# A change to a kernel

A Trainium2 kernel in raw Bass. Each change is traced through the code before it is run; then its result is given, and at the end why.

## The inputs

From the reference program:

~~~python
D_MODEL = 1024
BATCH = 1
SEQ = 512
DEPTH = 1
CHUNK = 64
A_HEADS = D_MODEL // 128
A_HEAD_DIM = 64
A_LEFT_CHUNKS = 8
A_BAND = A_LEFT_CHUNKS + 1
A_MAX_REL = 128
B_HEADS = D_MODEL // 128
B_Q_LORA = D_MODEL // 4
B_KV_LORA = D_MODEL // 8
B_NOPE = 64
B_ROPE = 32
B_V_DIM = 64
B_QK_DIM = B_NOPE + B_ROPE
ROPE_THETA = 10000.0
Q_BLOCK = 128
A_WIDTH = A_HEADS * A_HEAD_DIM
B_WIDTH = B_HEADS * B_V_DIM
D_MIX = A_WIDTH + B_WIDTH
IN_COLS = 3 * A_WIDTH + B_Q_LORA + B_KV_LORA + B_ROPE
D_FF = ((8 * D_MODEL // 3 + 127) // 128) * 128
EPS = 1e-6
NEG_INF = -1e30
CONV_WIDTH = D_MODEL // 2
RWKV_WIDTH = D_MODEL - CONV_WIDTH
RWKV_HEAD = 64
RWKV_HEADS = RWKV_WIDTH // RWKV_HEAD
CONV_K = 31
DECAY_LORA = 64
A_LORA = 64
GATE_LORA = 160
D_FF_2 = 2816
FFN_CONV_K = 3
N_RWKV_IN = 3 * RWKV_WIDTH + DECAY_LORA + A_LORA + GATE_LORA
N_IN = 2 * CONV_WIDTH + N_RWKV_IN
RMS_EPS = 1e-6
LN_EPS = 1e-5
LNX_EPS = 64e-5
_drawn_inputs = setup_inputs
def setup_inputs(seed=0):
    out = dict(first_inputs(seed))
    for name, value in second_inputs(seed + 1).items():
        if name != "x":
            out[name + "_2"] = value
    return out
def setup_inputs(seed=0):
    import zlib
    import numpy as np
    out = dict(_drawn_inputs(seed))
    spreads = {}
    factors = {'mix_norm': 4.59,
     'a_q_norm': 8.0,
     'a_k_norm': 8.0,
     'b_q_lat_norm': 8.0,
     'b_kv_lat_norm': 7.97,
     'b_q_nope_norm': 8.0,
     'b_q_rope_norm': 8.0,
     'b_k_nope_norm': 8.0,
     'b_k_rope_norm': 8.0,
     'ffn2_norm': 2.696,
     'mix_pre_g_2': 2.737,
     'mix_post_g_2': 3.769,
     'conv_dw_b_2': 7.093,
     'conv_ln_g_2': 15.96,
     'conv_ln_b_2': 37.096,
     'w2_2': 5.873,
     'k_k_2': 39.82,
     'k_a_2': 3.992,
     'lnx_g_2': 18.68,
     'lnx_b_2': 50.85,
     'ffn_pre_g_2': 2.869,
     'ffn_post_g_2': 4.144,
     'ffn_dw_b_2': 7.506}
    for name, (base, spread) in spreads.items():
        noise = np.random.default_rng([zlib.crc32(name.encode()), seed]).standard_normal(out[name].shape)
        drawn = base * np.exp(spread * noise) if base else spread * noise
        out[name] = __import__('jax').numpy.asarray(drawn.astype(out[name].dtype))
    for name, factor in factors.items():
        out[name] = (out[name] * factor).astype(out[name].dtype)
    return out
~~~

## The kernel

This version passes the check below. Parts that the changes do not touch are left out, as marked.

~~~python
from contextlib import ExitStack
import numpy as np
import concourse.bass as bass
from concourse import mybir
P = 128
T = 512
NT = T // P
D = 1024
KD = D // P
DFF = 2816
KF = DFF // P
CH = 64
NC = T // CH
RING = 4
SLAB = KD * P
DOWN_CUT = [(0, 8), (8, 16), (16, 22)]
CONV_K = 31
# ... lines 18 to 25 left out
SLABS = [("gu1", 2 * KF), ("down1", 24), ("in1", 16), ("uq", 2), ("ukv", 1), ("out1", 8),
# ... lines 27 to 33 left out
SLAB_AT, N_SLABS = starts(SLABS)
# ... lines 35 to 83 left out
def build(nc, x_in, slabs, ada_in, vec_in, both_in, block1_in, block2_in, rope_in, relb_in, lora_in, g2b_in,
          y_out):
    ctx = ExitStack()
    with ctx:
        base = -(-nc.sbuf_base // 64) * 64
        cursor = [base]
        def place(name, cols, dt=F32, offset=None):
            if offset is None:
                offset = cursor[0]
                cursor[0] += -(-4 * cols // 32) * 32
            return nc.alloc_sbuf_tensor_at(name, [P, cols], dt, offset=offset)
        def tiles(t, n, w=T):
            return t[:, 0:n * w].rearrange("p (n w) -> p n w", n=n)
        xT_t = place("xT", KD * T)
        h_at = cursor[0]
# ... lines 99 to 112 left out
        tmp = tiles(tmp_t, 6)
        act_hi, act_lo = tiles(acth_t, KF), tiles(actl_t, KF)
        def slot(name, at, n, dt=F32, w=T):
            assert at * T + n * w <= 2 * KF * T, name
            return tiles(place(name, n * w, dt, offset=arena + 4 * T * at), n, w)
# ... lines 118 to 120 left out
        cq_hi, cq_lo = slot("cq_hi", 26, 2, F32R), slot("cq_lo", 28, 2, F32R)
        ckv_hi, ckv_lo = slot("ckv_hi", 30, 1, F32R), slot("ckv_lo", 31, 1, F32R)
        rope, vb, relb = slot("rope", 32, 2), slot("vb", 34, 4), slot("relb", 38, 2)
# ... lines 124 to 140 stand in the diff
        def vec(k, j=0, n=1):
            return vec_t[:, VEC_AT[k] + j:VEC_AT[k] + j + n]
        def const(k):
            for t, at, cols in ((both_t, BOTH_AT, BOTH_COLS), (block1_t, BLOCK1_AT, BLOCK1_COLS),
                                (block2_t, BLOCK2_AT, BLOCK2_COLS)):
                if k in at:
                    return t[:, at[k]:at[k] + dict(cols)[k]]
# ... lines 148 to 152 left out
        n_std, n_rs = small_t[:, 0:4], small_t[:, 4:8]
# ... lines 154 to 156 left out
        rk_rs, d_end, omka = small_t[:, 200:216], small_t[:, 216:232], small_t[:, 232:236]
        sems = {}
        def S(name):
            if name not in sems:
                sems[name] = ctx.enter_context(nc.semaphore(name))
            return sems[name]
        def chunk(m, e, g, c):
            return m[CH * e:CH * e + CH, g, CH * c:CH * c + CH]
# ... lines 165 to 168 left out
        block = ctx.enter_context(nc.Block())
# ... lines 170 to 201 left out
        def _(pe):
            mm = nc.tensor.matmul
# ... lines 204 to 207 left out
            def product(out, n, r, act_h, act_l, ks=range(KD), first=0, start=True, stop=True, wait_k=None):
                pe.wait_ge(S("w_split"), n + 1)
                for i, k in enumerate(ks):
# ... lines 211 to 215 left out
                    last = passes(out, hi, lo, act_h[:, first + k, :], act_l[:, first + k, :], a, b)
# ... lines 217 to 222 left out
            def stat(out, square, mask, start, width):
                for t in range(NT):
                    last = mm(out[:, width * t:width * t + width], square[:, P * t:P * t + P], mask,
                              start=start and t == 0, stop=True, skip_group_check=True)
                return last
            def spread(out, cols, heads):
                w = P // heads
                for t in range(NT):
                    for e in range(heads):
                        c = cols[:, heads * t + e:heads * t + e + 1].to_broadcast([P, w])
                        if heads == 1:
                            last = nc.tensor.transpose(out[:, P * t:P * t + P], c, ident)
                        else:
                            last = mm(out[w * e:w * e + w, P * t:P * t + P], c, ident, start=True, stop=True,
                                      skip_group_check=True)
                return last
# ... lines 239 to 390 left out
            def turn(s):
# ... lines 392 to 394 left out
                for kt in range(s % NT + 1):
                    last = nc.tensor.transpose(bank[3 + s % 2][:, P * kt:P * kt + P], prob[:, s % 3, P * kt:P * kt + P], ident)
                last.then_inc(S("turned"), 1)
            def values(h):
# ... lines 399 to 402 left out
                for kt in range(NT):
                    last = mm(bank[5 + (h // 2) % 2][CH * (h % 2):CH * (h % 2) + CH, P * kt:T],
# ... lines 405 to 431 left out
            def project(m):
                if m >= 4:
                    pe.wait_ge(S("in2_raw"), m - 3 if m <= 18 else 16 + (m - 19) // 2)
                product(bank[m % 4], at + m, (at + m) % RING, h_hi, h_lo, wait_k=after_norm("mixpre") if m == 0 else None)\
                    .then_inc(S("slab_done"), 1)
            made = []
            def made_in(pairs, name, g, half, bk=None, cs=range(NC)):
                out = bank[len(made) % 6]
                if len(made) >= 6:
                    before, value = made[-6]
                    pe.wait_ge(S("rk_" + before), value)
                made.append((name, 2 * half + g + 1))
                for i, (lhs, rhs, skip) in enumerate(pairs):
                    for c in range(NC):
                        if c < skip:
                            continue
                        for e in range(2):
                            r = const("eye64")[CH * e:CH * e + CH, :] if rhs is None else chunk(rhs, e, g, c)
                            last = mm(out[CH * e:CH * e + CH, CH * c:CH * c + CH], chunk(lhs, e, g, c), r,
                                      start=i == 0 and c == 0, stop=i == len(pairs) - 1, skip_group_check=True)
# ... lines 452 to 501 stand in the diff
                    made_in([(mP, mQ, 0)], "q1", g, half)
                    made_in([(mQ, mP, 0)], "p1", g, half)
# ... lines 504 to 510 left out
                for g in range(2):
# ... lines 512 to 515 left out
                    made_in([(mP, mQ, 0)], "q3", g, half)
                for g in range(2):
# ... lines 518 to 523 stand in the diff
                        made_in([(mR, None, 0)], f"rt{lvl}", g, half)
                        made_in([(off, mR, 0)], f"y{lvl}", g, half)
                    for g in range(2):
# ... lines 527 to 532 stand in the diff
                    ready("tq", g, half)
                    made_in([(mMT, tokV, 0)], "x", g, half)
                    made_in([(mR, tokQ, 0)], "w", g, half)
                for g in range(2):
# ... lines 537 to 539 left out
                    made_in([(mW, tokB, 0)], "g", g, half)
                for g in range(2):
# ... lines 542 to 552 stand in the diff
                        for e in range(2):
                            last = mm(bank[6 + g][CH * e:CH * e + CH, CH * c:CH * c + CH], chunk(mG, e, g, c),
                                      chunk(src, e, g, 0 if c == 1 else c), start=True, stop=True, skip_group_check=True)
                        last.then_inc(S(f"rk_step{g}"), 1)
# ... lines 557 to 565 stand in the diff
                    v = 2 * half + g + 1
                    pe.wait_ge(S("rk_dsq"), v)
                    stat(bank[7], tmp[:, g, :], const("head2"), True, 2).then_inc(S("rk_dst"), 1)
# ... lines 569 to 575 stand in the diff
                made.append(("y", 2 * half + g + 1))
                for c in range(NC):
                    for e in range(2):
                        o = out[CH * e:CH * e + CH, CH * c:CH * c + CH]
# ... lines 580 to 586 stand in the diff
            def made_plain(name, lhs, rhs, g, half):
                out = bank[len(made) % 6]
                before, value = made[-6]
# ... lines 590 to 618 stand in the diff
            at = SLAB_AT["up"]
            def up_pair(i, u, wait_k=None):
                for m in range(2):
                    n = 2 * u + m
                    pe.wait_ge(S("taps"), i * 4 + (n + 1))
                    product(bank[n], i * 4 + (at + n), (at + n) % RING, h_hi, h_lo,
                            wait_k=wait_k if m == 0 else None).then_inc(S("slab_done"), 1)
# ... lines 626 to 632 left out
        def _(act):
# ... lines 634 to 701 left out
            def softmax(s):
                h, q = divmod(s, NT)
                L = P * (q + 1)
# ... lines 705 to 709 left out
                src = prob[:, s % 3, 0:L] if h < 8 else bank[s % 3][:, 0:L]
# ... lines 711 to 749 left out
            def raw_in(m):
                act.wait_ge(S("slab_done"), SLAB_AT["in2"] + m + 1)
                if m >= 2:
                    act.wait_ge(S("in2_shifted"), m - 1)
                else:
                    act.wait_ge(S("shift_zero"), 1)
                f(shift[:, m % 2, 4:516], bank[m % 4][:, :], ACT.Copy).then_inc(S("in2_raw"), 1)
            moved = [0]
            def move(name, dst, g, half, n_before, scale=1.0):
                n = MADE * half + n_before
                act.wait_ge(S("rk_mm"), n + 1)
                f(dst[:, g, :], bank[n % 6][:, :], ACT.Copy, scale=scale).then_inc(S("rk_" + name), 1)
            def head_std(stat_name, v, done, eps, scale):
# ... lines 763 to 769 stand in the diff
                        act.wait_ge(S("lora_mm"), 3 * G + i + 1)
                        src = bank[4 + (3 * G + i) % 2][:, :]
# ... lines 772 to 795 stand in the diff
                    move("q1", mQ, g, half, 18 + 2 * g)
                    move("p1", mP, g, half, 18 + 2 * g + 1)
                for g in range(2):
                    act.wait_ge(S("rk_mm"), MADE * half + 22 + 3 * g + 3)
                    move("q2", mQ, g, half, 22 + 3 * g + 1)
                    move("p2", mP, g, half, 22 + 3 * g + 2)
# ... lines 802 to 807 stand in the diff
                        act.wait_ge(S("rk_" + ("r3" if lvl == 1 else "r4")), 2 * half + g + 1)
# ... lines 809 to 814 stand in the diff
                n += 4
                for g in range(2):
# ... lines 817 to 820 left out
                for g in range(2):
                    move("d", mQ, g, half, n + 2 + g)
# ... lines 823 to 851 stand in the diff
            norm_squares("mixpost", mid_a, lambda j: act.wait_ge(S("mid_a"), j + 1))
            norm_squares("ffnpre", xT, lambda j: act.wait_ge(S("norm_lo"), 8 * 5 + j + 1))
            norm_hi("ffnpre")
            with act.Fori(0, KF // 2) as i:
                for u in range(2):
                    act.wait_ge(S("up_product"), i * 2 + (u + 1))
                    for m in range(2):
                        n = 2 * u + m
                        act.wait_ge(S("slab_done"), i * 4 + (SLAB_AT["up"] + n + 1))
                        w2 = vec_t[:, bass.ds(i * 12 + (VEC_AT["ffn_dw_w"] + 3 * n + 2), 1)]
                        b = vec_t[:, bass.ds(i * 4 + (VEC_AT["ffn_dw_b"] + n), 1)]
                        f(tmp[:, n, :], bank[n][:, :], ACT.Identity, bias=b, scale=w2).then_inc(S("tap2"), 1)
                    act.wait_ge(S("taps"), i * 4 + (4 + 2 * u + 1))
                    f(tmp[:, 2 * u, :], tmp[:, 2 * u, :], ACT.Silu).then_inc(S("up_silu"), 1)
            norm_squares("ffnpost", mid_h, lambda j: act.wait_ge(S("mid_h"), j + 1))
        @block.vector
        def _(dve):
            v = nc.vector
            step = [0]
            def link(ins):
                step[0] += 1
                ins.then_inc(S("vector_step"), 1)
                dve.wait_ge(S("vector_step"), step[0])
# ... lines 875 to 956 left out
            def apply(dst, gain, scale=None):
                r = applied[0]
                dve.wait_ge(S("hd_spread"), r + 1)
                ins = v.scalar_tensor_tensor(out=dst, in0=dst, scalar=gain, in1=bank[6 if r % 2 == 0 else 4][:, :],
# ... lines 961 to 1086 left out
            v.memset(tmp_t[:, 2 * T + 516:2 * T + 520], 0.0).then_inc(S("shift_zero"), 1)
            link(v.tensor_scalar(omka, vec("k_a", 0, 4), -1.0, 1.0, ALU.mult, ALU.add))
            def shifted(m, dst, rows_=slice(0, P)):
                raw = shift[:, m % 2, :]
                dve.wait_ge(S("in2_raw"), m + 1)
                link(v.tensor_tensor(dst, raw[rows_, 3:515], raw[rows_, 4:516], ALU.subtract))
                v.scalar_tensor_tensor(out=dst, in0=dst, scalar=vec("mu", m)[rows_, :], in1=raw[rows_, 4:516],
                                       op0=ALU.mult, op1=ALU.add).then_inc(S("in2_shifted"), 1)
            def move(name, half, n_before, g, ins):
                n = MADE * half + n_before
                dve.wait_ge(S("rk_mm"), n + 1)
# ... lines 1098 to 1136 stand in the diff
                    move("p0", half, 8 + 5 * g, g, lambda b: masked(mP, b, "np0", g))
                    dve.wait_ge(S("rk_p0"), n0 + g + 1)
                    v.tensor_tensor(rows(mR, g), rows(mP, g), every_chunk(const("eye64")), ALU.add).then_inc(S("rk_r0"), 1)
                    n = MADE * half + 8 + 5 * g + 1
                    dve.wait_ge(S("rk_mm"), n + 1)
                    masked(mO1, bank[n % 6], "off32", g)
                    masked(mO2, bank[n % 6], "off64", g)
                    masked(mQ, bank[n % 6], "nq0", g).then_inc(S("rk_q0"), 1)
# ... lines 1145 to 1167 stand in the diff
                         lambda b: v.tensor_tensor(rows(mG, g), b[:, :].rearrange("p (c t) -> p c t", c=NC),
                                                   every_chunk(const("eye64")), ALU.add))
                n += 4
                for g in range(2):
                    de = d_end[:, 8 * g:8 * g + 8].unsqueeze(2).to_broadcast([P, NC, CH])
# ... lines 1173 to 1180 stand in the diff
                        dve.wait_ge(S("rk_hd"), n0 + g + 1)
# ... lines 1182 to 1188 stand in the diff
                    dve.wait_ge(S("rk_dstd"), G + 1)
                    v.reciprocal(r, r).then_inc(S("rk_drs"), 1)
                    dve.wait_ge(S("rk_dspread"), G + 1)
                    link(v.scalar_tensor_tensor(out=mP[:, g, :], in0=mQ[:, g, :], scalar=vec("lnx_g", G), in1=bank[6][:, :],
# ... lines 1193 to 1237 stand in the diff
                dve.wait_ge(S("slab_done"), SLAB_AT["out2"] + m + 1)
                sum_squares("mixpost", m - 1)
                v.tensor_copy(mid_a[:, m, :], bank[m % 4][:, :]).then_inc(S("mid_a"), 1)
            norm_add("mixpost", mid_a, "ffnpre")
            norm_split("ffnpre", gs["ffnpre"])
            with dve.Fori(0, KF // 2) as i:
                for u in range(2):
                    for m in range(2):
# ... lines 1246 to 1248 left out
                        v.scalar_tensor_tensor(out=tmp[:, n, 1:T], in0=bank[n][:, 0:T - 1], scalar=w[1], in1=tmp[:, n, 1:T],
                                               op0=ALU.mult, op1=ALU.add).then_inc(S("tap1"), 1)
# ... lines 1251 to 1268 left out
def _layout(inp):
# ... lines 1270 to 1294 left out
    for half in range(2):
# ... lines 1296 to 1329 left out
    lora = np.stack([np.concatenate([w["w2_2"], w["a2_2"]], 0), w["g2_2"][:P]], 1)
# ... lines 1331 to 1347 left out
~~~

## The check

Each version is built for the chip and then run in the instruction-level simulator with its race detector on. The run must end, and the outputs must be finite and agree with the reference within bounds. A version can fail by a data race, a semaphore race, a deadlock, NaN or inf, wrong values, a read of memory that it has not written, or a refusal by the build. The simulator fills memory that was never written with NaN and refuses most reads of bytes that still belong to an earlier tile.

## Change 1, to the kernel above

~~~diff
--- before.py
+++ after.py
@@ -124,17 +124,20 @@
         adaw = slot("adaw", 40, 2, w=SLAB)
         probT = slot("probT", 23, 8)
         prob = slot("prob", 31, 3)
-        rk_r, rk_k, rk_v, rk_w, rk_a, rk_g = (slot("rk_" + n, 2 * i, 2) for i, n in enumerate("rkvwag"))
-        tokV, tokK, tokB, tokQ = (slot("tok_" + n, 12 + 2 * i, 2) for i, n in enumerate("vkbq"))
-        mMT, mMR, mAR = (slot("m_" + n, 20 + 2 * i, 2) for i, n in enumerate(("mt", "mr", "ar")))
-        mP, mQ, mR, mO1, mO2 = (slot("m_" + n, 26 + 2 * i, 2) for i, n in enumerate(("p", "q", "r", "o1", "o2")))
-        rk_b, y_keep = slot("rk_b", 36, 2), slot("y_keep", 38, 2)
-        lora, lora_act = slot("lora", 40, 2), slot("lora_act", 42, 2)
-        mW, mX, mZ, mS = rk_k, rk_w, rk_a, rk_v
+        conv_in, conv_out, conv_gate = slot("conv_in", 0, 4, w=T + 32), slot("conv_out", 5, 4), slot("conv_gate", 9, 1)
+        rk_r, rk_k, rk_v = (slot("rk_" + n, 10 + 4 * i, 4) for i, n in enumerate("rkv"))
+        rk_w, rk_a, rk_g = (slot("rk_" + n, 22 + 2 * i, 2) for i, n in enumerate("wag"))
+        mP, mQ, mR, mO1, mO2 = (slot("m_" + n, 28 + 2 * i, 2) for i, n in enumerate(("p", "q", "r", "o1", "o2")))
+        rk_b, lora, lora_act = slot("rk_b", 38, 2), slot("lora", 40, 2), slot("lora_act", 42, 2)
+        tokV, tokK, tokB, tokQ, mMT, mMR, mAR = (
+            tiles(place("h_" + n, 2 * T, offset=h_at + 8 * T * i), 2)
+            for i, n in enumerate(("tok_v", "tok_k", "tok_b", "tok_q", "mt", "mr", "ar")))
+        mX, mZ = rk_w, rk_a
         mG, mHD = mO1, mO2
         g2b, lora_act2 = g2b_t, tmp[:, 5, :]
         shift = tmp_t[:, 2 * T:2 * T + 2 * 516].rearrange("p (n w) -> p n w", n=2)
-        conv_in, conv_out, conv_gate = slot("conv_in", 0, 4, w=T + 32), slot("conv_out", 5, 4), slot("conv_gate", 9, 2)
+        def of_half(m, half):
+            return m[:, 2 * half:2 * half + 2, :]
         mid_a = slot("mid_a", 0, KD)
         mid_h = tiles(place("mid_h", KD * T, offset=h_at), KD)
         bank = [ctx.enter_context(nc.psum_tensor(f"bank{i}", [P, T], F32))[:, :] for i in range(8)]
@@ -452,50 +455,55 @@
                 return last.then_inc(S("rk_mm"), 1)
             def ready(name, g, half):
                 pe.wait_ge(S("rk_" + name), 2 * half + g + 1)
-            def recurrence(half):
-                for g in range(2):
-                    G = 2 * half + g
+            def lora_products(half):
+                for n in range(6 * half, 6 * half + 6):
+                    G, i = divmod(n, 3)
                     fs = slice(P * G, P * G + P)
-                    for i in range(3):
-                        n = 3 * G + i
-                        if n == 0:
-                            pe.wait_ge(S("lora_in"), 48)
-                            pe.wait_ge(S("lora_act"), 3)
-                        if n >= 2:
-                            pe.wait_ge(S("lora_out"), n - 1)
-                        out = bank[4 + n % 2]
-                        if i < 2:
-                            r = slice(CH * i, CH * i + CH)
-                            mm(out[:, :], lora[r, 0, fs], lora_act[r, 0, :], start=True, stop=True).then_inc(S("lora_mm"), 1)
-                        else:
-                            mm(out[:, :], lora[:, 1, fs], lora_act[:, 1, :], start=True, stop=False)
-                            mm(out[:, :], g2b[0:32, fs], lora_act2[0:32, :], start=False, stop=True).then_inc(S("lora_mm"), 1)
+                    if n == 0:
+                        pe.wait_ge(S("lora_in"), 48)
+                        pe.wait_ge(S("lora_act"), 3)
+                    if n >= 2:
+                        pe.wait_ge(S("lora_out"), n - 1)
+                    out = bank[4 + n % 2]
+                    if i < 2:
+                        r = slice(CH * i, CH * i + CH)
+                        mm(out[:, :], lora[r, 0, fs], lora_act[r, 0, :], start=True, stop=True).then_inc(S("lora_mm"), 1)
+                    else:
+                        mm(out[:, :], lora[:, 1, fs], lora_act[:, 1, :], start=True, stop=False)
+                        mm(out[:, :], g2b[0:32, fs], lora_act2[0:32, :], start=False, stop=True).then_inc(S("lora_mm"), 1)
+            def key_norms(half):
                 for g in range(2):
                     v = 2 * half + g + 1
                     pe.wait_ge(S("rk_ksq"), v)
                     if v > 1:
-                        pe.wait_ge(S("rk_rsd"), v - 1)
+                        pe.wait_ge(S("rk_rsd" if g else "rk_dstd"), v - 1)
                     stat(bank[7], tmp[:, g, :], const("head2"), True, 2).then_inc(S("rk_kst"), 1)
-                for g in range(2):
-                    v = 2 * half + g + 1
-                    pe.wait_ge(S("rk_krs"), 2 * half + 2)
-                    spread(bank[6], rk_rs[:, 8 * g:8 * g + 8], 2).then_inc(S("rk_kspread"), 1)
-                    pe.wait_ge(S("rk_bz"), v)
-                    mm(bank[7][:, :], const("block"), mR[:, g, :], start=True, stop=True).then_inc(S("rk_bsum"), 1)
-                    pe.wait_ge(S("rk_bonus"), v)
-                for g in range(2):
-                    pe.wait_ge(S("lora_out"), 6 * half + 6)
+            def key_spread(half, g):
+                v = 2 * half + g + 1
+                pe.wait_ge(S("rk_krs"), 2 * half + 2)
+                if v > 1:
+                    pe.wait_ge(S("rk_bonus"), v - 1)
+                pe.wait_ge(S("rk_rsd"), 2 * half + 2)
+                spread(bank[6], rk_rs[:, 8 * g:8 * g + 8], 2).then_inc(S("rk_kspread"), 1)
+                pe.wait_ge(S("rk_bz"), v)
+                mm(bank[7][:, :], const("block"), mR[:, g, :], start=True, stop=True).then_inc(S("rk_bsum"), 1)
+            def recurrence(half):
+                r_, k_, v_ = (of_half(m, half) for m in (rk_r, rk_k, rk_v))
+                mW, mS = k_, v_
+                for g in range(2):
+                    pe.wait_ge(S("in2_shifted"), 9 + 6 * half)
+                    made_in([(v_, None, 0)], "tv", g, half)
+                for g in range(2):
                     ready("factors", g, half)
-                    made_in([(rk_v, None, 0)], "tv", g, half)
-                    made_in([(rk_k, None, 0)], "tk", g, half)
+                    made_in([(k_, None, 0)], "tk", g, half)
                     made_in([(rk_a, None, 0)], "tb", g, half)
                     made_in([(rk_w, None, 0)], "tq", g, half)
                 for g in range(2):
                     made_in([(rk_a, rk_w, 0)], "p0", g, half)
                     made_in([(rk_w, rk_a, 0)], "q0", g, half)
-                    made_in([(rk_k, rk_w, 0)], "mt", g, half)
-                    made_in([(rk_a, rk_r, 0)], "ar", g, half)
-                    made_in([(rk_k, rk_r, 0)], "mr", g, half)
+                    made_in([(k_, rk_w, 0)], "mt", g, half)
+                    made_in([(rk_a, r_, 0)], "ar", g, half)
+                    made_in([(k_, r_, 0)], "mr", g, half)
                 for g in range(2):
                     ready("p0", g, half)
                     ready("q0", g, half)
@@ -518,6 +526,8 @@
                     ready("r2", g, half)
                     ready("q3", g, half)
                     made_in([(mQ, mR, 0)], "r3", g, half)
+                if half:
+                    conv_mean()
                 for lvl, off in ((1, mO1), (2, mO2)):
                     for g in range(2):
                         ready("r3" if lvl == 1 else "r4", g, half)
@@ -527,6 +537,8 @@
                         ready(f"rt{lvl}", g, half)
                         ready(f"y{lvl}", g, half)
                         made_in([(mP, mQ, 0)], "r4" if lvl == 1 else "r5", g, half)
+                    if half and lvl == 1:
+                        conv_stats()
                 for g in range(2):
                     ready("mt", g, half)
                     ready("r5", g, half)
@@ -542,11 +554,15 @@
                     ready("z", g, half)
                     made_in([(tokK, tokV, 0), (tokB, mZ, 0)], "hd", g, half)
                     made_in([(mW, mAR, 0)], "rho", g, half)
+                if half:
+                    conv_spread()
                 for c in range(1, NC - 1):
                     for g in range(2):
                         if c == 1:
                             ready("hd", g, half)
                             ready("g", g, half)
+                            if half:
+                                pe.wait_ge(S("conv_t"), 4)
                         else:
                             pe.wait_ge(S(f"rk_state{g}"), (NC - 2) * half + c - 1)
                         src = mHD if c == 1 else mS
@@ -557,9 +573,8 @@
                 for g in range(2):
                     pe.wait_ge(S(f"rk_state{g}"), (NC - 2) * (half + 1))
                     ready("rho", g, half)
-                    made_y(g, half)
-                for g in range(2):
-                    v = 2 * half + g + 1
+                    made_y(g, half, r_, mS)
+                for g in range(2):
                     ready("y", g, half)
                     made_plain("d", const("center"), mP, g, half)
                 for g in range(2):
@@ -569,7 +584,7 @@
                     pe.wait_ge(S("rk_drs"), v)
                     spread(bank[6], rk_rs[:, 8 * g:8 * g + 8], 2).then_inc(S("rk_dspread"), 1)
                     pe.wait_ge(S("rk_out"), v)
-            def made_y(g, half):
+            def made_y(g, half, r_, mS):
                 out = bank[len(made) % 6]
                 before, value = made[-6]
                 pe.wait_ge(S("rk_" + before), value)
@@ -580,7 +595,7 @@
                         mm(o, chunk(tokV, e, g, c), chunk(mMR, e, g, c), start=c == 0, stop=False, skip_group_check=True)
                         if c:
                             s = mHD if c == 1 else mS
-                            mm(o, chunk(s, e, g, 0 if c == 1 else c), chunk(rk_r, e, g, c), start=False, stop=False,
+                            mm(o, chunk(s, e, g, 0 if c == 1 else c), chunk(r_, e, g, c), start=False, stop=False,
                                skip_group_check=True)
                         last = mm(o, chunk(mZ, e, g, c), chunk(mAR, e, g, c), start=False, stop=True, skip_group_check=True)
                 last.then_inc(S("rk_mm"), 1)
@@ -590,29 +605,38 @@
                 pe.wait_ge(S("rk_" + before), value)
                 made.append((name, 2 * half + g + 1))
                 mm(out[:, :], lhs, rhs[:, g, :], start=True, stop=True).then_inc(S("rk_mm"), 1)
-            for m in range(9):
+            def conv_mean():
+                for j in range(4):
+                    pe.wait_ge(S("conv"), 4 * (CONV_K - 1) + j + 1)
+                    last = mm(bank[6][:, :], const("mean512"), conv_out[:, j, :], start=j == 0, stop=j == 3)
+                last.then_inc(S("conv_mean"), 1)
+            def conv_stats():
+                for j in range(4):
+                    pe.wait_ge(S("conv_square"), j + 1)
+                    stat(bank[7], tmp[:, j, :], const("ones"), j == 0, 1).then_inc(S("conv_stat"), 1)
+            def conv_spread():
+                pe.wait_ge(S("conv_rs"), 1)
+                pe.wait_ge(S("conv_d"), 4)
+                spread(bank[6], n_rs, 1).then_inc(S("conv_spread"), 1)
+            for m in range(23):
                 project(m)
-            pe.wait_ge(S("in2_raw"), 9)
-            recurrence(0)
-            pe.wait_ge(S("rk_d"), 2)
-            for m in range(9, 15):
-                project(m)
-            pe.wait_ge(S("in2_raw"), 15)
-            recurrence(1)
-            pe.wait_ge(S("rk_d"), 4)
-            for m in range(15, 23):
-                project(m)
-            for j in range(4):
-                pe.wait_ge(S("conv"), 4 * (CONV_K - 1) + j + 1)
-                if j == 0:
+                if m == 9:
+                    lora_products(0)
+                if m == 11:
+                    key_norms(0)
+                if m in (13, 14):
+                    key_spread(0, m - 13)
+            for half in range(2):
+                if half:
+                    lora_products(1)
+                    key_norms(1)
+                    key_spread(1, 0)
+                    key_spread(1, 1)
+                else:
                     pe.wait_ge(S("in2_raw"), 19)
-                last = mm(bank[0][:, :], const("mean512"), conv_out[:, j, :], start=j == 0, stop=j == 3)
-            last.then_inc(S("conv_mean"), 1)
-            for j in range(4):
-                pe.wait_ge(S("conv_square"), j + 1)
-                stat(bank[7], tmp[:, j % 2, :], const("ones"), j == 0, 1).then_inc(S("conv_stat"), 1)
-            pe.wait_ge(S("conv_rs"), 1)
-            spread(bank[6], n_rs, 1).then_inc(S("conv_spread"), 1)
+                pe.wait_ge(S("rk_bonus"), 2 * half + 2)
+                recurrence(half)
+            pe.wait_ge(S("rk_out"), 4)
             short("out2", "mid_a", 0, lambda k: pe.wait_ge(S("mix_split"), k + 1), "mixpost")
             norm_stats("ffnpre")
             norm_spread("ffnpre")
@@ -763,7 +787,7 @@
                 act.wait_ge(S(stat_name), v)
                 g = (v - 1) % 2
                 f(rk_rs[:, 8 * g:8 * g + 8], bank[7][:, 0:8], ACT.Sqrt, bias=eps, scale=scale).then_inc(S(done), 1)
-            def recurrence(half):
+            def lora_outs(half):
                 for g in range(2):
                     G = 2 * half + g
                     for i, (dst, bias) in enumerate(((rk_w, "w0"), (rk_a, "a0"), (rk_g, None))):
@@ -772,24 +796,30 @@
                         if bias:
                             f(dst[:, g, :], src, ACT.Sigmoid, bias=vec(bias, G)).then_inc(S("lora_out"), 1)
                         else:
+                            if half:
+                                act.wait_ge(S("rk_out"), 2)
                             f(dst[:, g, :], src, ACT.Copy).then_inc(S("lora_out"), 1)
-                for g in range(2):
-                    v = 2 * half + g + 1
-                    act.wait_ge(S("rk_kk"), v)
+            def key_squares(half):
+                for g in range(2):
+                    act.wait_ge(S("rk_kk"), 2 * half + g + 1)
                     f(tmp[:, g, :], mP[:, g, :], ACT.Square).then_inc(S("rk_ksq"), 1)
+            def key_stds(half):
                 for g in range(2):
                     head_std("rk_kst", 2 * half + g + 1, "rk_rsd", 0.0, 1.0)
-                for g in range(2):
-                    v = 2 * half + g + 1
-                    act.wait_ge(S("rk_cum"), v)
+            def decays(half):
+                for g in range(2):
+                    act.wait_ge(S("rk_cum"), 2 * half + g + 1)
                     f(mMR[:, g, :], mO1[:, g, :], ACT.Exp, scale=-DECAY).then_inc(S("rk_exp"), 1)
                     f(mAR[:, g, :], mO1[:, g, :], ACT.Exp, scale=DECAY).then_inc(S("rk_exp"), 1)
                     f(tokQ[:, g, :], mO2[:, g, :], ACT.Exp, scale=-DECAY).then_inc(S("rk_exp"), 1)
-                for g in range(2):
-                    move("tv", tokV, g, half, 4 * g)
-                    move("tk", tokK, g, half, 4 * g + 1)
-                    move("tb", tokB, g, half, 4 * g + 2, scale=-1.0)
-                    move("tq", tokQ, g, half, 4 * g + 3)
+            def recurrence(half):
+                mW = of_half(rk_k, half)
+                for g in range(2):
+                    move("tv", tokV, g, half, g)
+                for g in range(2):
+                    move("tk", tokK, g, half, 2 + 3 * g)
+                    move("tb", tokB, g, half, 3 + 3 * g, scale=-1.0)
+                    move("tq", tokQ, g, half, 4 + 3 * g)
                 for g in range(2):
                     act.wait_ge(S("rk_mm"), MADE * half + 18 + 2 * g + 2)
                     act.wait_ge(S("rk_r0"), 2 * half + g + 1)
@@ -802,6 +832,10 @@
                 for g in range(2):
                     act.wait_ge(S("rk_mm"), MADE * half + 28 + 2 * g + 2)
                     move("q3", mQ, g, half, 28 + 2 * g + 1)
+                if half:
+                    for j in range(4):
+                        act.wait_ge(S("conv_d"), j + 1)
+                        f(tmp[:, j, :], conv_out[:, j, :], ACT.Square).then_inc(S("conv_square"), 1)
                 n = 34
                 for lvl in (1, 2):
                     for g in range(2):
@@ -809,6 +843,9 @@
                         move(f"rt{lvl}", mP, g, half, n + 2 * g)
                         move(f"y{lvl}", mQ, g, half, n + 2 * g + 1)
                     n += 6
+                if half:
+                    act.wait_ge(S("conv_stat"), 4)
+                    f(n_std, bank[7][:, 0:4], ACT.Sqrt, bias=1e-5, scale=1.0 / 512).then_inc(S("conv_std"), 1)
                 for g in range(2):
                     move("x", mX, g, half, n + 2 * g)
                     move("w", mW, g, half, n + 2 * g + 1)
@@ -823,29 +860,30 @@
                     act.wait_ge(S("rk_d"), 2 * half + g + 1)
                     f(tmp[:, g, :], mQ[:, g, :], ACT.Square).then_inc(S("rk_dsq"), 1)
                     head_std("rk_dst", 2 * half + g + 1, "rk_dstd", 64e-5, 1.0 / 64)
-            for m in range(9):
+            for m in range(15):
                 raw_in(m)
                 if m == 3:
                     act.wait_ge(S("in2_shifted"), 3)
                     f(lora_act[0:CH, 0, :], lora_act[0:CH, 0, :], ACT.Tanh).then_inc(S("lora_act"), 1)
                     f(lora_act[:, 1, :], lora_act[:, 1, :], ACT.Sigmoid).then_inc(S("lora_act"), 1)
                     f(lora_act2[0:32, :], lora_act2[0:32, :], ACT.Sigmoid).then_inc(S("lora_act"), 1)
-            recurrence(0)
-            for m in range(9, 15):
-                raw_in(m)
-            recurrence(1)
+                if m == 9:
+                    lora_outs(0)
+                if m == 11:
+                    key_squares(0)
+                    key_stds(0)
             for j in range(4):
                 act.wait_ge(S("slab_done"), SLAB_AT["in2"] + 15 + 2 * j + 2)
-                if j >= 2:
-                    act.wait_ge(S("in2_raw"), 15 + j - 1)
-                f(conv_gate[:, j % 2, :], bank[(15 + 2 * j + 1) % 4][:, :], ACT.Sigmoid).then_inc(S("conv_gate"), 1)
-            for j in range(4):
-                act.wait_ge(S("conv_d"), j + 1)
-                if j >= 2:
-                    act.wait_ge(S("conv_stat"), j - 1)
-                f(tmp[:, j % 2, :], conv_out[:, j, :], ACT.Square).then_inc(S("conv_square"), 1)
-            act.wait_ge(S("conv_stat"), 4)
-            f(n_std, bank[7][:, 0:4], ACT.Sqrt, bias=1e-5, scale=1.0 / 512).then_inc(S("conv_std"), 1)
+                if j >= 1:
+                    act.wait_ge(S("in2_raw"), 15 + j)
+                f(conv_gate[:, 0, :], bank[(15 + 2 * j + 1) % 4][:, :], ACT.Sigmoid).then_inc(S("conv_gate"), 1)
+            for half in range(2):
+                if half:
+                    lora_outs(1)
+                    key_squares(1)
+                    key_stds(1)
+                decays(half)
+                recurrence(half)
             for j in range(4):
                 act.wait_ge(S("conv_t"), j + 1)
                 f(conv_out[:, j, :], conv_out[:, j, :], ACT.Silu, bias=vec("conv_ln_b", j)).then_inc(S("conv_silu"), 1)
@@ -1098,39 +1136,53 @@
                 ins(bank[n % 6]).then_inc(S("rk_" + name), 1)
             def masked(dst, src, mask, g):
                 return v.tensor_tensor(rows(dst, g), src[:, :].rearrange("p (c t) -> p c t", c=NC), every_chunk(const(mask)), ALU.mult)
-            def recurrence(half):
-                m0 = 3 + 6 * half
-                for i, dst in enumerate((rk_r, rk_k, rk_v)):
-                    for g in range(2):
-                        shifted(m0 + 2 * i + g, dst[:, g, :])
-                n0 = 2 * half
-                for g in range(2):
-                    G = n0 + g
-                    dve.wait_ge(S("in2_shifted"), m0 + 6)
-                    v.tensor_scalar(mP[:, g, :], rk_k[:, g, :], vec("k_k", G), None, ALU.mult).then_inc(S("rk_kk"), 1)
-                    dve.wait_ge(S("lora_out"), 3 * G + 3)
-                    link(v.tensor_scalar(mQ[:, g, :], rk_a[:, g, :], vec("k_a", G), omka[:, G:G + 1], ALU.mult, ALU.add))
-                    link(v.tensor_tensor(rk_k[:, g, :], rk_k[:, g, :], mQ[:, g, :], ALU.mult))
-                    v.scalar_tensor_tensor(out=mR[:, g, :], in0=rk_r[:, g, :], scalar=vec("r_k", G), in1=rk_k[:, g, :],
-                                           op0=ALU.mult, op1=ALU.mult).then_inc(S("rk_bz"), 1)
-                    link(v.tensor_tensor_scan(mO1[:, g, :], const("keep"), rk_w[:, g, :], 0.0, ALU.mult, ALU.add))
-                    v.tensor_tensor(mO2[:, g, :], mO1[:, g, :], rk_w[:, g, :], ALU.subtract).then_inc(S("rk_cum"), 1)
+            def shifted_half(half, i):
+                shifted(3 + 6 * half + i, (rk_r, rk_k, rk_v)[i // 2][:, 2 * half + i % 2, :])
+            def prepare(half, g):
+                G = 2 * half + g
+                r_, k_ = rk_r[:, G, :], rk_k[:, G, :]
+                dve.wait_ge(S("in2_shifted"), 9 + 6 * half)
+                v.tensor_scalar(mP[:, g, :], k_, vec("k_k", G), None, ALU.mult).then_inc(S("rk_kk"), 1)
+                dve.wait_ge(S("lora_out"), 3 * G + 3)
+                link(v.tensor_scalar(mQ[:, g, :], rk_a[:, g, :], vec("k_a", G), omka[:, G:G + 1], ALU.mult, ALU.add))
+                link(v.tensor_tensor(k_, k_, mQ[:, g, :], ALU.mult))
+                v.scalar_tensor_tensor(out=mR[:, g, :], in0=r_, scalar=vec("r_k", G), in1=k_,
+                                       op0=ALU.mult, op1=ALU.mult).then_inc(S("rk_bz"), 1)
+                link(v.tensor_tensor_scan(mO1[:, g, :], const("keep"), rk_w[:, g, :], 0.0, ALU.mult, ALU.add))
+                v.tensor_tensor(mO2[:, g, :], mO1[:, g, :], rk_w[:, g, :], ALU.subtract).then_inc(S("rk_cum"), 1)
+            def key_rs(half):
                 for g in range(2):
                     r = rk_rs[:, 8 * g:8 * g + 8]
-                    dve.wait_ge(S("rk_rsd"), n0 + g + 1)
+                    dve.wait_ge(S("rk_rsd"), 2 * half + g + 1)
                     link(v.tensor_scalar(r, r, 1e-12, None, ALU.max))
                     v.reciprocal(r, r).then_inc(S("rk_krs"), 1)
-                for g in range(2):
-                    dve.wait_ge(S("rk_kspread"), n0 + g + 1)
-                    link(v.tensor_tensor(mP[:, g, :], mP[:, g, :], bank[6][:, :], ALU.mult))
-                    dve.wait_ge(S("rk_bsum"), n0 + g + 1)
-                    v.tensor_tensor(rk_b[:, g, :], rk_v[:, g, :], bank[7][:, :], ALU.mult).then_inc(S("rk_bonus"), 1)
+            def key_scale(half, g):
+                G = 2 * half + g
+                dve.wait_ge(S("rk_kspread"), G + 1)
+                link(v.tensor_tensor(mP[:, g, :], mP[:, g, :], bank[6][:, :], ALU.mult))
+                dve.wait_ge(S("rk_bsum"), G + 1)
+                v.tensor_tensor(rk_b[:, g, :], rk_v[:, G, :], bank[7][:, :], ALU.mult).then_inc(S("rk_bonus"), 1)
+            taps = [(k, j) for k in range(CONV_K) for j in range(4)]
+            def convolve(n):
+                for k, j in taps[:n]:
+                    w, src = vec("conv_w", CONV_K * j + k), conv_in[:, j, 2 + k:2 + k + T]
+                    if k == 0:
+                        dve.wait_ge(S("in2_raw"), 15 + j + 1)
+                        v.tensor_scalar(conv_out[:, j, :], src, w, vec("conv_b", j), ALU.mult, ALU.add).then_inc(S("conv"), 1)
+                        continue
+                    dve.wait_ge(S("conv"), 4 * (k - 1) + j + 1)
+                    v.scalar_tensor_tensor(out=conv_out[:, j, :], in0=src, scalar=w, in1=conv_out[:, j, :],
+                                           op0=ALU.mult, op1=ALU.add).then_inc(S("conv"), 1)
+                del taps[:n]
+            def recurrence(half):
+                n0 = 2 * half
+                r_, k_, mS = (of_half(m, half) for m in (rk_r, rk_k, rk_v))
                 for g in range(2):
                     dve.wait_ge(S("rk_exp"), 3 * (n0 + g) + 3)
                     link(v.tensor_tensor(rk_a[:, g, :], rk_a[:, g, :], mP[:, g, :], ALU.mult))
                     v.tensor_tensor(rk_a[:, g, :], rk_a[:, g, :], mAR[:, g, :], ALU.mult)
-                    v.tensor_tensor(rk_k[:, g, :], rk_k[:, g, :], mAR[:, g, :], ALU.mult)
-                    v.tensor_tensor(rk_r[:, g, :], rk_r[:, g, :], mMR[:, g, :], ALU.mult)
+                    v.tensor_tensor(k_[:, g, :], k_[:, g, :], mAR[:, g, :], ALU.mult)
+                    v.tensor_tensor(r_[:, g, :], r_[:, g, :], mMR[:, g, :], ALU.mult)
                     v.tensor_copy(d_end[:, 8 * g:8 * g + 8], rows(mMR, g)[:, :, CH - 1])
                     v.tensor_tensor(rk_w[:, g, :], mP[:, g, :], tokQ[:, g, :], ALU.mult).then_inc(S("rk_factors"), 1)
                 for g in range(2):
@@ -1145,23 +1197,36 @@
                     move("mt", half, 8 + 5 * g + 2, g, lambda b: masked(mMT, b, "su", g))
                     move("ar", half, 8 + 5 * g + 3, g, lambda b: masked(mAR, b, "niu", g))
                     move("mr", half, 8 + 5 * g + 4, g, lambda b: masked(mMR, b, "iu", g))
+                    convolve(5)
                 def add_r(name, n_before, g, op=ALU.add):
                     move(name, half, n_before, g, lambda b: v.tensor_tensor(mR[:, g, :], mR[:, g, :], b[:, :], op))
                 for g in range(2):
                     dve.wait_ge(S("rk_r0"), n0 + g + 1)
                     add_r("r1", 22 + 3 * g, g)
+                    convolve(7)
                 for g in range(2):
                     dve.wait_ge(S("rk_r1"), n0 + g + 1)
                     add_r("r2", 28 + 2 * g, g)
+                    convolve(6)
                 for g in range(2):
                     dve.wait_ge(S("rk_r2"), n0 + g + 1)
                     add_r("r3", 32 + g, g)
+                    convolve(5)
+                if half:
+                    convolve(len(taps))
+                    dve.wait_ge(S("conv_mean"), 1)
+                    for j in range(4):
+                        v.tensor_tensor(conv_out[:, j, :], conv_out[:, j, :], bank[6][:, :], ALU.subtract).then_inc(S("conv_d"), 1)
                 n = 34
                 for lvl in (1, 2):
                     for g in range(2):
                         dve.wait_ge(S("rk_r3" if lvl == 1 else "rk_r4"), n0 + g + 1)
                         add_r("r4" if lvl == 1 else "r5", n + 4 + g, g, ALU.subtract)
+                        convolve(6 if lvl == 1 else 4)
                     n += 6
+                if half:
+                    dve.wait_ge(S("conv_std"), 1)
+                    v.reciprocal(n_rs, n_std).then_inc(S("conv_rs"), 1)
                 n += 4
                 for g in range(2):
                     move("g", half, n + 2 * g + 1, g,
@@ -1173,8 +1238,13 @@
                     move("hd", half, n + 2 * g, g,
                          lambda b: v.tensor_tensor(rows(mHD, g), b[:, :].rearrange("p (c t) -> p c t", c=NC), de, ALU.mult))
                     move("rho", half, n + 2 * g + 1, g,
-                         lambda b: v.tensor_tensor(rk_r[:, g, :], rk_r[:, g, :], b[:, :], ALU.add))
+                         lambda b: v.tensor_tensor(r_[:, g, :], r_[:, g, :], b[:, :], ALU.add))
                 n += 4
+                if half:
+                    dve.wait_ge(S("conv_spread"), 1)
+                    for j in range(4):
+                        v.scalar_tensor_tensor(out=conv_out[:, j, :], in0=conv_out[:, j, :], scalar=vec("conv_ln_g", j),
+                                               in1=bank[6][:, :], op0=ALU.mult, op1=ALU.mult).then_inc(S("conv_t"), 1)
                 for c in range(1, NC - 1):
                     for g in range(2):
                         dve.wait_ge(S(f"rk_step{g}"), (NC - 2) * half + c)
@@ -1182,7 +1252,6 @@
                         v.scalar_tensor_tensor(out=mS[:, g, CH * (c + 1):CH * (c + 2)], in0=bank[6 + g][:, CH * c:CH * c + CH],
                                                scalar=d_end[:, 8 * g + c:8 * g + c + 1], in1=mHD[:, g, CH * c:CH * c + CH],
                                                op0=ALU.mult, op1=ALU.add).then_inc(S(f"rk_state{g}"), 1)
-                out = y_keep if half == 0 else rk_b
                 for g in range(2):
                     G = n0 + g
                     r = rk_rs[:, 8 * g:8 * g + 8]
@@ -1193,45 +1262,38 @@
                                                 op0=ALU.mult, op1=ALU.mult))
                     link(v.scalar_tensor_tensor(out=mP[:, g, :], in0=mP[:, g, :], scalar=vec("lnx_b", G), in1=rk_b[:, g, :],
                                                 op0=ALU.add, op1=ALU.add))
-                    v.tensor_tensor(out[:, g, :], mP[:, g, :], rk_g[:, g, :], ALU.mult).then_inc(S("rk_out"), 1)
+                    v.tensor_tensor(r_[:, g, :], mP[:, g, :], rk_g[:, g, :], ALU.mult).then_inc(S("rk_out"), 1)
             shifted(0, lora_act[:, 0, :])
             shifted(1, lora_act[:, 1, :])
             shifted(2, lora_act2[0:32, :], slice(0, 32))
-            recurrence(0)
-            recurrence(1)
-            dve.wait_ge(S("rk_out"), 4)
             for j in range(4):
-                link(v.memset(conv_in[:, j, 0:32], 0.0))
+                v.memset(conv_in[:, j, 0:32], 0.0).then_inc(S("conv_zero"), 1)
+            for m in range(3, 15):
+                shifted_half((m - 3) // 6, (m - 3) % 6)
+                if m in (9, 10):
+                    prepare(0, m - 9)
+                if m == 11:
+                    key_rs(0)
+                if m in (13, 14):
+                    key_scale(0, m - 13)
             for j in range(4):
                 dve.wait_ge(S("conv_gate"), j + 1)
-                v.tensor_tensor(conv_in[:, j, 32:], conv_gate[:, j % 2, :], bank[(15 + 2 * j) % 4][:, :], ALU.mult)\
+                v.tensor_tensor(conv_in[:, j, 32:], conv_gate[:, 0, :], bank[(15 + 2 * j) % 4][:, :], ALU.mult)\
                     .then_inc(S("in2_raw"), 1)
-            for k in range(CONV_K):
-                for j in range(4):
-                    w, src = vec("conv_w", CONV_K * j + k), conv_in[:, j, 2 + k:2 + k + T]
-                    if k == 0:
-                        dve.wait_ge(S("in2_raw"), 15 + j + 1)
-                        v.tensor_scalar(conv_out[:, j, :], src, w, vec("conv_b", j), ALU.mult, ALU.add).then_inc(S("conv"), 1)
-                        continue
-                    dve.wait_ge(S("conv"), 4 * (k - 1) + j + 1)
-                    v.scalar_tensor_tensor(out=conv_out[:, j, :], in0=src, scalar=w, in1=conv_out[:, j, :],
-                                           op0=ALU.mult, op1=ALU.add).then_inc(S("conv"), 1)
-            dve.wait_ge(S("conv_mean"), 1)
-            for j in range(4):
-                dve.wait_ge(S("conv"), 4 * (CONV_K - 1) + j + 1)
-                v.tensor_tensor(conv_out[:, j, :], conv_out[:, j, :], bank[0][:, :], ALU.subtract).then_inc(S("conv_d"), 1)
-            dve.wait_ge(S("conv_std"), 1)
-            v.reciprocal(n_rs, n_std).then_inc(S("conv_rs"), 1)
-            dve.wait_ge(S("conv_spread"), 1)
-            for j in range(4):
-                dve.wait_ge(S("conv_d"), j + 1)
-                v.scalar_tensor_tensor(out=conv_out[:, j, :], in0=conv_out[:, j, :], scalar=vec("conv_ln_g", j),
-                                       in1=bank[6][:, :], op0=ALU.mult, op1=ALU.mult).then_inc(S("conv_t"), 1)
-            dve.wait_ge(S("slab_done"), SLAB_AT["out2"])
+            dve.wait_ge(S("conv_zero"), 4)
+            for half in range(2):
+                if half:
+                    for g in range(2):
+                        prepare(1, g)
+                    key_rs(1)
+                    for g in range(2):
+                        key_scale(1, g)
+                recurrence(half)
+            dve.wait_ge(S("rk_out"), 4)
             for j in range(8):
                 if j < 4:
                     dve.wait_ge(S("conv_silu"), j + 1)
-                src = conv_out[:, j, :] if j < 4 else (y_keep if j < 6 else rk_b)[:, j % 2, :]
+                src = conv_out[:, j, :] if j < 4 else rk_r[:, j - 4, :]
                 link(v.tensor_copy(h_hi[:, j, :], src))
                 v.tensor_tensor(h_lo[:, j, :], src, h_hi[:, j, :], ALU.subtract).then_inc(S("mix_split"), 1)
             for m in range(KD):
~~~

### Trace

1. Hunks in order.
- Layout: conv_in, conv_out and conv_gate take arena 0-10; rk_r, rk_k and rk_v become four tiles wide (10-22); seven tok/m tensors move to `h_at + 8 * T * i`; y_keep goes.
- PE: recurrence is split into lora_products, key_norms, key_spread and recurrence. tv is made first. conv_mean, conv_stats and conv_spread use banks 6 and 7 inside half 1. All 23 projections run before recurrence.
- ACT: lora_outs, key_squares, key_stds and decays are split out; conv squares go to tmp 0-3; conv_gate has one slot.
- DVE: prepare, key_rs, key_scale and convolve are split out; the result goes to r_; conv_in is cleared with conv_zero; h_hi/h_lo are filled from rk_r.

2. Arena overlap. In units of T columns: conv_in 4*544 = 2176, so 0-4.25; conv_out 5-9; conv_gate 9-10; rk_r 10-14; rk_k 14-18; rk_v 18-22; w, a, g 22-28; mP to mO2 28-38; rk_b 38-40; lora 40-42; lora_act 42-44. Nothing overlaps, and the assert limit is 44. mid_a (0-8) is written only after out2 slab 0, which needs the splits of conv_out, so that reuse is ordered.

3. Does a tok/m tensor overwrite h while a projection reads it? The seven tensors cover 14T columns from h_at. The lines placing h_lo are left out; h_hi and h_lo would take 16T if adjacent. On ACT the first such write is in `decays(0)`, after the gate loop, whose j=3 trip waits `SLAB_AT["in2"] + 15 + 2 * j + 2` = 23 slabs. DVE first writes mMT after conv_gate 4, which follows that same wait. Every product has finished by then. At the other end, DVE writes h_hi after `dve.wait_ge(S("rk_out"), 4)`; rk_out 4 follows both d and hence both made_y, the last readers of tokV, mMR and mAR. Closed both ways.

4. Projection banks. Project 15..18 wait in2_raw 12..15; 19 and 20 wait 16; 21 and 22 wait 17. Gate pair j=0 reads banks 0 (m=16) and 3 (m=15); its DVE product makes in2_raw 16, freeing banks 3 and 0 for 19 and 20. Pair j=1 frees banks 1 and 2 for 21 and 22. The single conv_gate slot: j=1 waits in2_raw 16, after DVE used j=0. The two engines' in2_raw increments are ordered, since DVE has itself waited 15 in shifted(14).

5. Interleaving, tested for a cycle. m=9: PE projects 9, then lora; ACT runs raw_in(9) (in2_shifted 8), then lora_outs(0); DVE runs shifted(9), then prepare(0,0), waiting lora_out 3. m=10: prepare(0,1). m=11: ACT raw_in(11), squares after rk_kk 2, then stds; PE key_norms after project 11; DVE shifted(11), then key_rs. m=13: PE project 13, then key_spread(0,0) with rk_krs 2; DVE shifted(13), then key_scale. m=14: key_spread(0,1) waits rk_bonus 1. Each raw_in is served before the block that follows it, so no cycle appears. prepare(0,0) waits in2_shifted 9, covering r, k and v of half 0, m=3..8.

6. Banks 6 and 7 for the keys. key_norms v=2 waits rk_rsd 1; v=3 waits rk_dstd 2, the last reader of bank 7; v=4 waits rk_rsd 3. key_spread waits rk_rsd of both before bsum writes bank 7. Bank 6 before key_spread(1,0) was read for dspread, finished at rk_out 2, on which PE waited.

7. Made numbering. tv takes 0 and 1; tk, tb, tq take 2+3g, 3+3g, 4+3g, matching ACT's offsets; p0 starts at 8 as DVE expects. Counting on: 18, 22, 28, 32, 34, 40, 46, 50, 54, 58, 60, 62 per half. Half 0 starts on banks 0 and 1 after in2_raw 19; bank 4 comes at tq0, behind rk_factors, which implies lora_out 6. In half 1 tv takes 62 and 63, banks 2 and 3, waiting hd 2 and rho 2. Lora's banks 4 and 5 held y, on which PE waited; tk0 at 64 (bank 4) is behind rk_factors 3, hence lora_out 12.

8. Does half 1 preparation overwrite live half 0 data? DVE reaches prepare(1) after its own rk_out work, so y, d and their squares have been consumed; mP, mQ, mR, mG and mHD have no PE or ACT reader left. rk_w and rk_a are rewritten by ACT after lora_mm, issued after PE waited for rk_out 2; rk_g has an explicit `act.wait_ge(S("rk_out"), 2)`. mW and mS alias only their own half of rk_k and rk_v, so half 1's inputs survive half 0. r_ receives the output after made_y's reads; rk_r half 0 stays untouched until the mix.

9. Convolution taps. Half 0: 2*(5+7+6+5) = 46, then 12 and 8, giving 66. Half 1: 46 gives 112, and `convolve(len(taps))` does the last 12 of 124. conv increments run in list order, and each tap with k >= 1 waits 4*(k-1)+j+1. The zero columns are covered by conv_zero 4 before any tap; tap k=30 reads columns 32..544, the end of the row. The removed conv wait before the subtraction is replaced by conv_mean, which PE issues only after conv 124.

10. Conv norm inside half 1. Bank 6: conv_mean follows rk_bonus 4; spread waits conv_d 4; the c=1 step waits conv_t 4 before rewriting bank 6. Bank 7: stats follow rk_bonus 4; ACT's Sqrt leads to conv_rs, which PE awaits in conv_spread before the steps. Squares fill tmp 0-3: tmp 0 and 1 were last read for rk_kst 4, awaited by ACT; tmp 2 and 3 were shift, whose last reader was shifted(14). lora_act2 is tmp 5, untouched. Order: ACT squares precede rt1 moves; DVE subtraction precedes r4; PE conv_mean precedes lvl 1 and conv_stats follows it; conv_std precedes x and w on ACT, after both lvl moves. No wait points backward.

11. Names. mW and mS are local in each engine's recurrence that uses them, made_y takes r_ and mS, and mX and mZ remain outer. Every new operand is float32 SBUF or PSUM on PE, ACT or DVE; no GpSimd or DMA operand in PSUM is added. The Trainium skill's PSUM page requires engines on one bank and quadrant to be kept apart; the waits in steps 4, 6, 7 and 10 do so.

12. Nothing found stays open. The riskiest new access is ACT writing mMR over h storage, closed by the 23-slab wait; next is the shared bank 6 in half 1, closed by conv_t 4. What remains is the unseen h placement and left-out lines. The forecast is a pass.

Verdict before the run: it passes the check (chance of passing: 86 in 100).

### Result

The version passed the check.

## Why change 1 passed

A near version deadlocked:

~~~text
DeadlockException: Deadlock detected!
simulate(): machine quiescent with 7 timeline(s) still parked — deadlock:
  Core 0: ACT waits for PE, PE waits for ACT.
  The program has branches, so an instruction said to be still to come may never run.
  Core 0: ACT is stuck at I-8933 (Activation, kernel.py:840): conv_stat (Sem199) is 0 and must be >= 1. PE I-6215 (Matmult, kernel.py:228) would add 1, but comes 37 instructions after I-6175, where PE is stuck; 3 more instructions would add to it.
[cut]
~~~

From that version to this one:

~~~diff
--- before.py
+++ after.py
@@ -614,5 +614,5 @@
                 for j in range(4):
                     pe.wait_ge(S("conv_square"), j + 1)
-                    stat(bank[7], tmp[:, j % 2, :], const("ones"), j == 0, 1).then_inc(S("conv_stat"), 1)
+                    stat(bank[7], tmp[:, j, :], const("ones"), j == 0, 1).then_inc(S("conv_stat"), 1)
             def conv_spread():
                 pe.wait_ge(S("conv_rs"), 1)
@@ -836,7 +836,5 @@
                     for j in range(4):
                         act.wait_ge(S("conv_d"), j + 1)
-                        if j >= 2:
-                            act.wait_ge(S("conv_stat"), j - 1)
-                        f(tmp[:, j % 2, :], conv_out[:, j, :], ACT.Square).then_inc(S("conv_square"), 1)
+                        f(tmp[:, j, :], conv_out[:, j, :], ACT.Square).then_inc(S("conv_square"), 1)
                 n = 34
                 for lvl in (1, 2):
~~~

The fragile place is the conv norm inside half 1. On ACT, `if half:` puts all four squares before the lvl 1 moves `rt1` and `y1`. On PE, `if half and lvl == 1: conv_stats()` comes after lvl 1's `r4` products, which wait on those moves through `ready(f"rt{lvl}", g, half)`. So no square may wait for `conv_stat`.

`f(tmp[:, j, :], conv_out[:, j, :], ACT.Square)` gives each j its own slot, and `stat(bank[7], tmp[:, j, :], ...)` reads that slot. ACT therefore needs only `conv_d` here and goes on to the moves. Its first wait on `conv_stat` is `act.wait_ge(S("conv_stat"), 4)`, after both levels' moves.

The near version used `tmp[:, j % 2, :]`, so j = 2 had to wait `act.wait_ge(S("conv_stat"), j - 1)`, that is 1. The message shows ACT at an Activation with conv_stat 0 and needing 1, while the PE Matmult that would add it comes 37 instructions after the one where PE is stuck. PE's blocking wait is not named; it is likely `ready("rt1", ...)`. The deciding rule, that each engine's own order must not make a wait depend on later work of its own, comes from the code; the message confirms the cycle.

The trace in hindsight. The forecast was right. Step 10 decided it: it set ACT's squares before the `rt1` moves and PE's `conv_stats` after lvl 1, gave the four tmp slots, and found that no wait points backward. It did not say that two slots would have closed the cycle.

The recounts hold: 66 taps in half 0, 112 before the last 12 of 124, and 62 made products per half.

Step 3 rests partly on the unprinted placing of h_lo, and step 12 carries that doubt. The passing run settles it for this check only; the chip was not run.

To carry over. When statistics are moved into another engine's ordered sequence, check that a slot-reuse wait in the producer does not need a consumer placed after products that need the producer's later work; count the buffer slots against that order.
